# A change to a kernel

A Trainium2 kernel in Tile. Each change is traced through the code before it is run; then its result is given, and at the end why.

## The inputs

From the reference program:

~~~python
D_MODEL = 1024
BATCH = 1
SEQ = 512
DEPTH = 2
D_FF = 2816
FFN_HALF = 0.5
DN_HEAD_DIM = 128
DN_HEADS = D_MODEL // 128
DN_WIDTH = DN_HEADS * DN_HEAD_DIM
DN_CONV = 4
DN_CHUNK = 64
SB_HEAD_DIM = 128
SB_HEADS = D_MODEL // 128
SB_WIDTH = SB_HEADS * SB_HEAD_DIM
SB_BLOCK = 128
IN_SIZES = (3 * DN_WIDTH, DN_WIDTH, DN_HEADS, DN_HEADS, SB_WIDTH, SB_WIDTH, SB_WIDTH, D_MODEL, D_MODEL)
N_IN = 4 * DN_WIDTH + 2 * DN_HEADS + 3 * SB_WIDTH + 2 * D_MODEL
RMS_EPS = 1e-6
L2_EPS = 1e-6
kernel_name = "hybrid_deltanet_stickbreaking_macaron"
_drawn_inputs = setup_inputs
def setup_inputs(seed: int = 0) -> dict:
    key = jax.random.key(seed)
    ks = jax.random.split(key, 20)
    L = DEPTH
    def dense(k, shape, fan_in):
        return jax.random.normal(k, shape, jnp.float32) * (fan_in ** -0.5)
    def gain(k, shape):
        return 1.0 + 0.1 * jax.random.normal(k, shape, jnp.float32)
    dt = jnp.exp(jax.random.uniform(ks[8], (L, DN_HEADS), jnp.float32, math.log(1e-3), math.log(1e-1)))
    return {
        "x": jax.random.normal(ks[0], (BATCH, SEQ, D_MODEL), jnp.float32),
        "ffn1_norm": gain(ks[1], (L, D_MODEL)),
        "ffn1_w_in": dense(ks[2], (L, D_MODEL, 2 * D_FF), D_MODEL),
        "ffn1_w_out": dense(ks[3], (L, D_FF, D_MODEL), D_FF),
        "mix_norm": gain(ks[4], (L, D_MODEL)),
        "w_in": dense(ks[5], (L, D_MODEL, N_IN), D_MODEL),
        "dn_conv_w": dense(ks[6], (L, DN_CONV, 3 * DN_WIDTH), DN_CONV),
        "dn_a_log": jnp.log(jax.random.uniform(ks[7], (L, DN_HEADS), jnp.float32, 1.0, 16.0)),
        "dn_dt_bias": dt + jnp.log(-jnp.expm1(-dt)),
        "dn_out_norm": gain(ks[9], (L, DN_HEAD_DIM)),
        "sb_q_norm": gain(ks[10], (L, SB_HEAD_DIM)),
        "sb_k_norm": gain(ks[11], (L, SB_HEAD_DIM)),
        "w_branch_a": dense(ks[12], (L, DN_WIDTH, D_MODEL), DN_WIDTH),
        "w_branch_b": dense(ks[13], (L, SB_WIDTH, D_MODEL), SB_WIDTH),
        "w_out": dense(ks[14], (L, D_MODEL, D_MODEL), D_MODEL),
        "ffn2_norm": gain(ks[15], (L, D_MODEL)),
        "ffn2_w_in": dense(ks[16], (L, D_MODEL, 2 * D_FF), D_MODEL),
        "ffn2_w_out": dense(ks[17], (L, D_FF, D_MODEL), D_FF),
    }
def setup_inputs(seed=0):
    import zlib
    import numpy as np
    out = dict(_drawn_inputs(seed))
    spreads = {}
    factors = {}
    for name, (base, spread) in spreads.items():
        noise = np.random.default_rng([zlib.crc32(name.encode()), seed]).standard_normal(out[name].shape)
        drawn = base * np.exp(spread * noise) if base else spread * noise
        out[name] = __import__('jax').numpy.asarray(drawn.astype(out[name].dtype))
    for name, factor in factors.items():
        out[name] = (out[name] * factor).astype(out[name].dtype)
    return out
~~~

## The kernel

This version passes the check below. Parts that the changes do not touch are left out, as marked.

~~~python
import heapq
from contextlib import ExitStack
import concourse.bass as bass
import concourse.tile as tile
from concourse import mybir
from concourse._compat import with_exitstack
F32 = mybir.dt.float32
F32R = mybir.dt.float32r
AF = mybir.ActivationFunctionType
ALU = mybir.AluOpType
AX = mybir.AxisListType
PSUM = bass.MemoryType.PSUM
P = 128
SEQ = 512
NTB = SEQ // P
D = 1024
KD = D // P
DFF = 2816
KF = DFF // P
DEPTH = 2
HEADS = 8
EPS = 1e-6
N_SB = 4 * D + 16
N_GA = N_SB + 3 * D
N_GB = N_GA + D
LEFT, RIGHT = "left", "right"
ORDER = (("D", 0), ("S", 0), ("D", 1), ("S", 1), ("D", 2), ("S", 2), ("D", 3), ("S", 3))
# ... lines 28 to 53 stand in the diff
    def both(self, *chains):
        q = [(self.t, i, c) for i, c in enumerate(chains)]
# ... lines 56 to 71 stand in the diff
        self.xop = e(tc.tile_pool(name="xop", bufs=1))
        self.wp = e(tc.tile_pool(name="wp", bufs=3))
        dram = e(tc.tile_pool(name="scr", bufs=1, space=bass.MemoryType.DRAM))
        self.scr_in = dram.tile([32, 32, 32], F32, name="scr_in")
        self.scr_out = dram.tile([32, 32, 32], F32, name="scr_out")
        self.osp = dram.tile([2, KD, P, SEQ], F32, name="osp")
        self.gsp = dram.tile([NG, P, SEQ], F32, name="gsp")
        self.xsp = dram.tile([KD, P, SEQ], F32, name="xsp")
        self.stat = e(tc.tile_pool(name="stat", bufs=1))
        self.acc = e(tc.tile_pool(name="acc", bufs=3, space=PSUM))
        self.dps = e(tc.tile_pool(name="dps", bufs=3, space=PSUM))
        self.sps = e(tc.tile_pool(name="sps", bufs=2, space=PSUM))
        self.chunks = self.weight_order(depth)
        self.raws = []
        self.parts = []
        self.r = None
# ... lines 88 to 94 left out
    def column(self, name, ap):
        nc = self.nc
        rows = ap.shape[0]
# ... lines 98 to 106 left out
    def constants(self, first):
        nc = self.nc
        self.vcol = {}
        self.ident = self.select("ident", ALU.is_equal, 0, 1, -1)
        self.ones = self.cst.tile([P, P], F32, name="ones")
        nc.gpsimd.memset(self.ones, 1.0)
        self.eps = self.cst.tile([P, 1], F32, name="eps")
        nc.gpsimd.memset(self.eps, EPS)
        self.column(*first)
    def more_constants(self, vecs, a_log, dt_bias):
        nc = self.nc
# ... lines 118 to 124 stand in the diff
        nc.gpsimd.memset(self.i0, 1.0)
        for q in range(4):
# ... lines 127 to 133 stand in the diff
        nc.scalar.dma_start(row[:, n:2 * n], dt_bias.rearrange("(o l) h -> o (l h)", o=1))
        ps = self.dps.tile([P, SEQ], F32, tag="dp", name="adt_ps")
        nc.tensor.matmul(ps[:, :2 * n], self.ones[0:1, :], row, start=True, stop=True)
        self.adt = c.tile([P, 2 * n], F32, name="adt")
        nc.vector.tensor_copy(self.adt, ps[:, :2 * n])
        self.nea = c.tile([P, n], F32, name="nea")
        nc.scalar.activation(self.nea, self.adt[:, 0:n], AF.Exp)
        nc.vector.tensor_scalar(self.nea, self.nea, -1.0, None, op0=ALU.mult)
        self.sbg = c.tile([P, DEPTH], F32, name="sbg")
# ... lines 143 to 150 left out
    def load_x(self, x):
        nc = self.nc
        self.open_x()
        with self.tc.tile_pool(name="xin", bufs=1) as xin:
            half = D // 2
            toks = []
            for h in range(2):
# ... lines 158 to 160 left out
                toks.append(tt)
# ... lines 162 to 175 left out
    def after_x(self, k):
# ... lines 177 to 187 left out
            self.ssq = sq = self.stat.tile([P, SEQ], F32, tag="ssq", name="ssq")
        else:
            sq = self.stat.tile([P, SEQ], F32, tag="sq", bufs=4, name="sq")
        nc.scalar.activation(sq, xk, AF.Square)
        if k:
            nc.gpsimd.tensor_add(self.ssq, self.ssq, sq)
        if k == KD - 1:
            self.weave.spawn(self.finish_norm(), 2500)
    def finish_norm(self):
# ... lines 197 to 203 stand in the diff
        nc.scalar.activation(y, tmp, AF.Exp, scale=-0.5)
        nc.vector.tensor_scalar(tmp, ps, 1.0 / D, EPS, op0=ALU.mult, op1=ALU.add)
        nc.vector.tensor_mul(tmp, tmp, y)
        nc.vector.tensor_mul(tmp, tmp, y)
        nc.vector.tensor_scalar(tmp, tmp, -0.5, 1.5, op0=ALU.mult, op1=ALU.add)
        nc.vector.tensor_mul(y, y, tmp)
        self.r = y
    def need_r(self):
        self.weave.until(lambda: self.r is not None)
    def weight_order(self, depth):
# ... lines 214 to 221 left out
        for l in range(depth):
            yield from ffn(w["ffn1_in"][l], w["ffn1_out"][l])
            yield w["in"][l], 0, KD, 4 * D, P
            for kind, pr in ORDER:
                if kind == "D":
                    for h in (2 * pr, 2 * pr + 1):
                        for s in (1, 0, 2, 3):
                            yield w["in"][l], 0, KD, s * D + h * P, P
                else:
                    for s in range(3):
                        for k0 in (0, 4):
                            yield w["in"][l], k0, 4, N_SB + s * D + pr * 2 * P, 2 * P
# ... lines 234 to 238 left out
            yield from ffn(w["ffn2_in"][l], w["ffn2_out"][l])
    def fetch(self):
        c = next(self.chunks, None)
        if c is None:
            return
        src, k0, nk, c0, n = c
        raw = self.wp.tile([P, 1024 // n, n], F32, tag="raw", bufs=2, name="raw")[:, :nk, :]
        self.nc.sync.dma_start(
            raw, src[k0 * P:(k0 + nk) * P, c0:c0 + n].rearrange("(k p) n -> p k n", p=P))
        self.raws.append(raw)
    def convert(self):
        if not self.raws:
            return
        nc = self.nc
        raw = self.raws.pop(0)
        nk, n = raw.shape[1:]
        wh = self.wp.tile([P, 1024 // n, n], F32R, tag="wh", bufs=3, name="wh")[:, :nk, :]
        wl = self.wp.tile([P, 1024 // n, n], F32R, tag="wl", bufs=3, name="wl")[:, :nk, :]
        nc.scalar.activation(wh, raw, AF.Copy)
        nc.vector.tensor_tensor(wl, raw, wh.bitcast(F32), op=ALU.subtract)
        self.parts.append((wh, wl))
    def feed(self, n):
        self.fetch()
    def next_weights(self):
# ... lines 263 to 265 left out
            self.convert()
            self.fetch()
        return self.parts.pop(0)
    def ahead(self):
        self.convert()
        self.fetch()
    def mm3(self, ps, w, x, start, stop):
        nc = self.nc
# ... lines 274 to 280 stand in the diff
        for u in range(units):
            wh, wl = self.next_weights()
            ps = self.acc.tile([P, SEQ], F32, tag="acc", name="pf")
            last = KD if units == 1 else KD - 1
            for k in range(last):
                self.mm3(ps, (wh[:, k, :], wl[:, k, :]), (xh[k], xl[k]), k == 0, k == KD - 1)
                if k == 1:
                    self.ahead()
            ws.append((wh, wl))
            pss.append(ps)
# ... lines 291 to 295 left out
    def proj_tm(self):
        nc = self.nc
        out = [self.acc.tile([P, 2, 256], F32, tag="acc", name="pt") for _ in range(2)]
        for k0 in (0, 4):
            wh, wl = self.next_weights()
            for a in range(2):
                for b in range(2):
                    ts = slice((2 * a + b) * P, (2 * a + b + 1) * P)
                    ps = out[a][:, b, :]
                    for k in range(4):
                        st = k0 + k == 0 and b == 0
                        sp = k0 + k == KD - 1
                        xh, xl = self.xh[k0 + k][:, ts], self.xl[k0 + k][:, ts]
# ... lines 309 to 315 stand in the diff
    def ffn(self, hid, finish):
        nc = self.nc
        hh, hl = [], []
        first = self.proj(units=2)
        self.need_r()
        r = self.r
        for f in range(KF):
            pg = self.proj() if f else first[0]
# ... lines 324 to 327 left out
            pu = self.proj() if f else first[1]
# ... lines 329 to 333 left out
            hh.append(h)
            hl.append(l)
        for n in range(KD):
            ps = self.acc.tile([P, SEQ], F32, tag="acc", name="po")
# ... lines 338 to 355 left out
    def token_scalars(self, l, pb):
        nc = self.nc
        m = self.mx
        ba = m.tile([16, SEQ], F32, tag="cb", bufs=2, name="ba")
        nc.vector.tensor_mul(ba, pb[:16, :], self.r[:16, :])
        ps = self.dps.tile([P, SEQ], F32, tag="dp", name="rc_ps")
        for b in range(NTB):
            nc.tensor.transpose(ps[:, b * P:(b + 1) * P], self.r[:, b * P:(b + 1) * P], self.ident)
        self.rc = m.tile([P, NTB], F32, name="rc")
        nc.vector.tensor_copy(self.rc, ps.rearrange("p (b i) -> p b i", i=P)[:, :, 0])
        self.rr = m.tile([P, NTB, 4], F32, name="rr")
# ... lines 367 to 377 stand in the diff
        self.beta = m.tile(sh, F32, name="beta")
        nc.scalar.activation(self.beta, bt[:, :, 0:8], AF.Sigmoid)
        y = m.tile(sh, F32, name="ts_y")
        a = m.tile(sh, F32, name="ts_a")
        e = m.tile(sh, F32, name="ts_e")
        s = m.tile(sh, F32, name="ts_s")
        s2 = m.tile(sh, F32, name="ts_s2")
        L8 = DEPTH * HEADS
        dtb = self.adt[:, L8 + l * HEADS:L8 + (l + 1) * HEADS].unsqueeze(1).to_broadcast(sh)
        nea = self.nea[:, l * HEADS:(l + 1) * HEADS].unsqueeze(1).to_broadcast(sh)
# ... lines 388 to 394 stand in the diff
        nc.vector.tensor_mul(s2, s, s)
        nc.vector.tensor_scalar(a, s2, 2.0 / 17, 2.0 / 15, op0=ALU.mult, op1=ALU.add)
        for n in (13, 11, 9, 7, 5, 3, 1):
            nc.vector.tensor_mul(a, a, s2)
            nc.vector.tensor_scalar(a, a, 2.0 / n, None, op0=ALU.add)
        nc.vector.tensor_mul(a, a, s)
# ... lines 401 to 407 stand in the diff
        nc.tensor.matmul(pg[:, 1, :], self.ones, gf, start=True, stop=True)
        gg = m.tile([P, 2, NTB, HEADS], F32, name="gg")
        nc.vector.tensor_copy(gg.rearrange("p a b h -> p a (b h)"), pg)
        self.eg = m.tile([P, 2, NTB, HEADS], F32, name="eg")
        nc.scalar.activation(self.eg, gg, AF.Exp)
        self.neg = m.tile(sh, F32, name="neg")
        nc.vector.tensor_scalar(self.neg, self.eg[:, 0], -1.0, None, op0=ALU.mult)
        self.wl_ = m.tile(sh, F32, name="wl_")
# ... lines 416 to 422 stand in the diff
        nc.gpsimd.memset(cb[:, 0:3], 0.0)
        nc.vector.tensor_mul(cb[:, 3:], ps, self.r)
        cw = [self.vcol["conv"][:, l * 96 + t * 24 + ch:l * 96 + t * 24 + ch + 1] for t in range(4)]
        nc.scalar.activation(out, cb[:, 0:SEQ], AF.Copy, scale=cw[0])
        for t in range(1, 4):
            nc.vector.scalar_tensor_tensor(out, cb[:, t:t + SEQ], cw[t], out, op0=ALU.mult, op1=ALU.add)
    def dn_pair(self, l, pr, ready=()):
        nc = self.nc
        qkv = self.mx.tile([P, 2, 4, SEQ], F32, tag="qkv", bufs=2, name="qkv")
        ready = list(ready)
        for hh in range(2):
            h = 2 * pr + hh
            for i, s in enumerate((1, 0, 2)):
                ps = ready.pop(0) if ready else self.proj()
                self.conv(ps, l, s * 8 + h, qkv[:, hh, i, :])
            nc.vector.tensor_mul(qkv[:, hh, 3, :], self.proj(), self.r)
        self.weave.spawn(self.dn_chain(l, pr, qkv), 1500)
# ... lines 440 to 451 stand in the diff
            yield from self.dn_stage1(st)
        yield from self.dn_inverse(pair)
        yield from self.weave.both(*[self.dn_levels(st) for st in pair])
        yield from self.weave.both(*[self.dn_recur(st) for st in pair])
        yield from self.weave.both(*[self.dn_out(st, l) for st in pair])
    def col(self, t, h):
        return t[:, :, h]
    def bc(self, ap):
        return ap.unsqueeze(2).to_broadcast([P, NTB, P])
    def dn_stage1(self, st):
# ... lines 462 to 466 left out
                                self.bc(self.col(self.g, h)), op=ALU.mult)
        sc = m.tile([P, 8, 2 * NTB], F32, tag="dsc", bufs=3, name="dsc")
        nk, y, t = sc[:, 0], sc[:, 1], sc[:, 2]
        for w in (1, 0):
            pk = self.dps.tile([P, NTB, P], F32, tag="dp", name="pk")
            for b in range(NTB):
                nc.tensor.transpose(pk[:, b, :], qk[:, w, b * P:(b + 1) * P], self.ident)
            sq = self.stat.tile([P, SEQ], F32, tag="sq", bufs=4, name="sq")
# ... lines 475 to 490 stand in the diff
        nc.vector.tensor_mul(wg, gam, self.col(self.wl_, h))
        nc.vector.tensor_scalar(rq, y[:, 4:8], P ** -0.5, None, op0=ALU.mult)
        nc.gpsimd.affine_select(out=e, in_=e, compare_op=ALU.is_ge, fill=0.0, base=0,
                                pattern=[[0, NTB], [1, P]], channel_multiplier=-1)
# ... lines 495 to 507 stand in the diff
            pq = self.dps.tile([P, 2, 2, P], F32, tag="dp", name="pq")
            for bb in range(2):
                b = 2 * b2 + bb
                nc.tensor.matmul(pq[:, bb], qk[:, 0, b * P:(b + 1) * P], qk[:, :, b * P:(b + 1) * P],
                                 start=True, stop=True)
            es = e[:, 2 * b2:2 * b2 + 2, :]
# ... lines 514 to 520 stand in the diff
        for b in range(4):
            dst = self.scr_in[hh * 16:hh * 16 + 16].rearrange("(c b) j i -> b j c i", b=4)[b]
            nc.sync.dma_start(dst, lt[32 * b:32 * b + 32, :, 32 * b:32 * b + 32])
        st.update(sc=sc, kw=kw, vr=vr, lt=lt, at=at, rq=rq)
# ... lines 525 to 531 stand in the diff
        t = m.tile([P, 8, 32], F32, tag="it", bufs=1, name="it")
        nc.vector.tensor_copy(t, self.i0)
        for st in pair:
            hh, lt = st["h"] % 2, st["lt"]
            for j in (0, 64):
# ... lines 537 to 550 stand in the diff
        for st in pair:
            hh = st["h"] % 2
            tt = m.tile([P, NTB, P], F32, tag="tt", bufs=2, name="tt")
# ... lines 554 to 571 stand in the diff
            for b in range(NTB):
# ... lines 573 to 583 stand in the diff
                    nc.tensor.matmul(pn[:, b, :], tt[:, b, :], p1[:, b, :], start=True, stop=True)
# ... lines 585 to 594 stand in the diff
        h = st["h"]
        for b in range(NTB):
            ts = slice(b * P, (b + 1) * P)
            first, last = b == 0, b == NTB - 1
            if not first:
                pa = self.dps.tile([P, 2, P], F32, tag="dp", name="pa")
                nc.tensor.matmul(pa[:, 0, :], st["qk"][:, 0, ts], st["s"], start=True, stop=True)
                nc.tensor.matmul(pa[:, 1, :], st["qk"][:, 1, ts], st["s"], start=True, stop=True)
                rhs = m.tile([P, P], F32, tag="rhs", bufs=2, name="rhs")
                nc.vector.scalar_tensor_tensor(rhs, pa[:, 0, :], self.neg[:, b, h:h + 1], st["vr"][:, b, :],
# ... lines 605 to 618 stand in the diff
            nc.tensor.matmul(po[:, 0, :], st["at"][:, b, :], y, start=True, stop=True)
            if not last:
                s = m.tile([P, P], F32, tag=f"s{h % 2}", bufs=2, name="s")
                if first:
                    nc.vector.tensor_copy(s, po[:, 1, :])
                else:
                    nc.vector.scalar_tensor_tensor(s, st["s"], self.eg[:, 1, b, h:h + 1], po[:, 1, :],
                                                   op0=ALU.mult, op1=ALU.add)
                st["s"] = s
            if first:
# ... lines 629 to 635 stand in the diff
        h, o, sc, rq = st["h"], st["vr"], st["sc"], st["rq"]
# ... lines 637 to 659 stand in the diff
        m = self.mx
        raws = []
        ss = m.tile([P, NTB, 4], F32, tag="sbss", bufs=1, name="sbss")
        for w in range(2):
            pts = self.proj_tm()
            raw = m.tile([P, NTB, 256], F32, tag=f"raw{w}", bufs=1, name="sraw")
            for a in range(2):
                rv = raw[:, 2 * a:2 * a + 2, :]
                sq = self.stat.tile([P, 2, 2, P], F32, tag="sq", bufs=4, name="sbsq")
                for b in range(2):
                    for hh in range(2):
                        nc.scalar.activation(sq[:, b, hh, :], pts[a][:, b, hh * P:(hh + 1) * P], AF.Square,
                                             accum_out=ss[:, 2 * a + b, 2 * w + hh:2 * w + hh + 1])
                nc.vector.tensor_copy(rv, pts[a])
            raws.append(raw)
        st = dict(v=None)
        self.weave.spawn(self.sb_chain(l, pr, raws, ss, st), 1500)
        pts = self.proj_tm()
        vh = m.tile([P, NTB, 256], F32R, tag="vh", bufs=1, name="vh")
        vl = m.tile([P, NTB, 256], F32R, tag="vl", bufs=1, name="vl")
        for b in range(NTB):
            src = pts[b // 2][:, b % 2, :]
            rc = self.rc[:, b:b + 1]
            nc.scalar.activation(vh[:, b, :], src, AF.Copy, scale=rc)
            nc.vector.scalar_tensor_tensor(vl[:, b, :], src, rc, vh[:, b, :].bitcast(F32),
                                           op0=ALU.mult, op1=ALU.subtract)
        st["v"] = vh, vl
    def sb_chain(self, l, pr, raws, ss, st):
        nc = self.nc
        m = self.mx
        v = m.tile([P, NTB, 4], F32, tag="sbv", bufs=1, name="sbv")
        y = m.tile([P, NTB, 4], F32, tag="sby", bufs=1, name="sby")
# ... lines 692 to 701 stand in the diff
                    v = raws[w][:, b, hh * P:(hh + 1) * P]
                    s = y[:, b, 2 * w + hh:2 * w + hh + 1]
                    if w == 0:
# ... lines 705 to 711 stand in the diff
        m = self.mx
        cs = slice(hh * P, (hh + 1) * P)
        fm = []
        for w in range(2):
            ps = self.sps.tile([P, SEQ], F32, tag="sp", name="qk_ps")
            for b in range(NTB):
                nc.tensor.transpose(ps[:, b * P:(b + 1) * P], raws[w][:, b, cs], self.ident)
            hi = m.tile([P, SEQ], F32R, tag=f"qkh{w}", bufs=1, name="qkh")
            lo = m.tile([P, SEQ], F32R, tag=f"qkl{w}", bufs=1, name="qkl")
            g = (self.sbg if w == 0 else self.vcol["sbk"])[:, l:l + 1]
# ... lines 722 to 733 stand in the diff
            ps = self.sps.tile([P, SEQ], F32, tag="sp", name="at_ps")
            o = first
            for j, b0 in blocks:
                for b in range(b0, NTB):
                    nc.tensor.transpose(ps[:, o:o + P], a[b][:, j * P:(j + 1) * P], self.ident)
                    o += P
            if i == 0:
                hi, lo = self.ah3
            else:
                hi = m.tile([P, o], F32R, tag=f"ah{i}", bufs=1, name="ah")
                lo = m.tile([P, o], F32R, tag=f"al{i}", bufs=1, name="al")
# ... lines 745 to 751 stand in the diff
            cols = slice(c0, c0 + SEQ - t0)
            v_h, v_l = vh[:, j, cs], vl[:, j, cs]
            dst = po[:, t0:]
# ... lines 755 to 773 stand in the diff
            dst = ps[:, c0:c0 + w]
# ... lines 775 to 781 stand in the diff
        s = m.tile([P, wd], F32, tag=f"s_{g}", bufs=1, name="sbs")
# ... lines 783 to 789 stand in the diff
            v = t[:, keys - P:keys - P + len(grp) * P]
# ... lines 791 to 808 stand in the diff
        lo = pool.tile([P, SEQ], F32R, tag=tag + "l", bufs=KD, name="spl_")
        nc.scalar.activation(hi, src, AF.Copy)
        nc.vector.tensor_tensor(lo, src, hi.bitcast(F32), op=ALU.subtract)
        return hi, lo
    def gate(self, n):
        nc = self.nc
        t = self.stat.tile([P, SEQ], F32, tag="gt", bufs=2, name="gt")
# ... lines 816 to 826 stand in the diff
        self.nc.scalar.activation(t, t, AF.Sigmoid)
        return t
    def mixer(self, l, gain_next):
        nc, tc = self.nc, self.tc
        gates = 0
        with tc.tile_pool(name="mx", bufs=1, reuse_waits="tile") as self.mx:
            m = self.mx
            self.ct = [m.tile([P, NTB, P], F32, name=f"ct{hh}") for hh in range(2)]
# ... lines 835 to 840 left out
            first = self.proj(units=2)
            self.need_r()
            self.weave.spawn(self.token_scalars(l, first[0]), 500)
            for kind, pr in ORDER:
                if kind == "S":
                    self.sb_pair(l, pr)
                else:
                    self.dn_pair(l, pr, first[1:])
                    first = ()
            while gates < NG - TAIL:
                self.gate(gates)
                gates += 1
            while self.weave.q:
                self.weave.step()
        with tc.tile_pool(name="mg", bufs=1, reuse_waits="tile") as mg:
            oa, ob = [], []
            self.weave.spawn(self.branch(mg, 0, oa))
            while gates < NG:
                self.gate(gates)
                gates += 1
            self.weave.until(lambda: len(oa) == HEADS)
            oa = [[p[i] for p in oa] for i in range(2)]
            self.weave.spawn(self.branch(mg, 1, ob))
            m = []
            for n in range(KD):
                g = self.load_gate(mg, n)
                t = mg.tile([P, SEQ], F32, name=f"m{n}")
                nc.vector.tensor_mul(t, self.proj(oa), g)
                m.append(t)
            self.weave.until(lambda: len(ob) == HEADS)
# ... lines 871 to 875 left out
            for n in range(KD):
                g = self.load_gate(mg, KD + n)
                nc.vector.tensor_mul(g, self.proj(ob), g)
                nc.gpsimd.tensor_add(m[n], m[n], g)
                ms.append(self.split(mg, m[n], "oa"))
            ms = [[p[i] for p in ms] for i in range(2)]
            self.begin_norm(gain_next)
            first = self.proj(ms, units=2)
            for n in range(KD):
                po = first[n] if n < 2 else self.proj(ms)
# ... lines 886 to 896 left out
def hybrid_trunk(ctx, tc, x, ffn1_norm, ffn1_w_in, ffn1_w_out, mix_norm, w_in, dn_conv_w, dn_a_log,
# ... lines 898 to 910 left out
    T.weave.spawn(T.more_constants([
# ... lines 912 to 915 left out
    for l in range(depth):
# ... lines 917 to 924 left out
        with tc.tile_pool(name="hid", bufs=1, reuse_waits="tile") as hid:
# ... lines 926 to 928 left out
        with tc.tile_pool(name="hid", bufs=1, reuse_waits="tile") as hid:
# ... lines 930 to 933 left out
def kernel(**inputs):
# ... lines 935 to 937 left out
    from concourse import mybir as _mybir
    from concourse.bass_utils import run_bass_kernel_spmd as _run
    nc = _bacc.Bacc("TRN2", target_bir_lowering=False, num_devices=1)
    arrays, args = {}, []
    for name in _INS:
        a = _np.ascontiguousarray(inputs[name])
        if a.dtype.kind in "iu":
            a = a.astype(_np.int64)
        arrays[f"in_{name}_dram"] = a
        args.append(nc.dram_tensor(f"in_{name}_dram", a.shape, _mybir.dt.from_np(a.dtype), kind="ExternalInput").ap())
    for i, (shape, dtype) in enumerate(_OUTS):
        dt = _mybir.dt.from_np(_np.dtype(dtype))
        args.append(nc.dram_tensor(f"out_{i}_dram", shape, dt, kind="ExternalOutput").ap())
    with _tile.TileContext(nc) as tc:
        hybrid_trunk(tc, *args)
# ... lines 953 to 955 left out
~~~

## The check

Each version is built for the chip and then run in the instruction-level simulator with its race detector on. The run must end, and the outputs must be finite and agree with the reference within bounds. A version can fail by a data race, a semaphore race, a deadlock, NaN or inf, wrong values, a read of memory that it has not written, or a refusal by the build. The simulator fills memory that was never written with NaN and refuses most reads of bytes that still belong to an earlier tile. Tile gives a tile its slot at its first write; tiles of one tag take their slots in the order in which the code first writes them, while other ready work may be reordered; a deadlock over slots is found when the kernel is built. The race detector takes semaphore waits and drains, with what follows from them, as order. Queue order serves between TensorE's matmuls and transposes, except in the row-tile case below; on another engine it does not order a compute instruction's write after an earlier compute instruction's read, whatever the distance. It also counts as data races, when nothing orders them, two engines on one PSUM bank and 32-partition quadrant, reads included; two matmuls from different row tiles of one tiling mode into one bank and quadrant; and two Pool instructions in which different Q7 cores both read or both write the same 16 partitions, the cores being counted from each operand's start partition. A wait on an engine's compute instruction covers its earlier compute instructions. Most reads of SBUF or PSUM bytes last written under another tensor's name are refused, padding included.

## Change 1, to the kernel above

~~~diff
--- before.py
+++ after.py
@@ -28,26 +28,47 @@
 NG = 2 * KD
 TAIL = 5
 OUT_SPLIT = ((0, 8), (8, 8), (16, 6))
-MM = 215.0
 class Weave:
-    def __init__(self):
+    COST = {"tensor": (0, 0.42), "vector": (90, 1.04), "scalar": (110, 0.84), "gpsimd": (120, 1.3)}
+    HOP = 120.0
+    def __init__(self, nc):
         self.t = 0.0
+        self.cur = 0.0
+        self.free = dict.fromkeys(("vector", "scalar", "gpsimd"), 0.0)
         self.q = []
         self.n = 0
+        for name in self.COST:
+            setattr(self, name, Engine(self, name, getattr(nc, name)))
+        self.sync = nc.sync
+    def charge(self, engine, op, sizes, args):
+        fixed, per = self.COST[engine]
+        n = max(sizes)
+        if engine == "tensor":
+            if op == "transpose":
+                ns = 0.84 * P
+            else:
+                ns = per * sizes[2] * (1 if args[1].dtype == F32R else 4)
+            self.t += ns
+            self.cur = max(self.cur, self.t)
+            return
+        if engine == "gpsimd" and op.startswith("tensor_t"):
+            per = 2.1
+        start = max(self.cur + self.HOP, self.free[engine])
+        self.cur = self.free[engine] = start + fixed + per * n
     def spawn(self, chain, delay=0.0):
         self.n += 1
-        heapq.heappush(self.q, (self.t + delay, self.n, chain))
+        heapq.heappush(self.q, (max(self.t, self.cur) + delay, self.n, chain))
     def step(self):
         ready, n, chain = heapq.heappop(self.q)
-        self.t = max(self.t, ready)
-        r = next(chain, None)
-        if r is not None:
-            self.t += r[0]
-            heapq.heappush(self.q, (self.t + r[1], n, chain))
-    def tick(self, ns):
-        self.t += ns
+        self.cur = self.t = max(self.t, ready)
+        extra = next(chain, None)
+        if extra is not None:
+            heapq.heappush(self.q, (max(self.t, self.cur) + extra, n, chain))
+        self.cur = self.t
+    def tick(self):
         while self.q and self.q[0][0] <= self.t:
             self.step()
+        self.cur = self.t
     def until(self, done):
         while not done():
             self.step()
@@ -56,16 +77,34 @@
         while q:
             ready, i, c = heapq.heappop(q)
             if ready > self.t:
-                yield 0, ready - self.t
-            r = next(c, None)
-            if r is not None:
-                yield r[0], 0
-                heapq.heappush(q, (self.t + r[1], i, c))
+                self.cur = self.t
+                yield ready - self.t
+            self.cur = self.t
+            extra = next(c, None)
+            if extra is not None:
+                heapq.heappush(q, (max(self.t, self.cur) + extra, i, c))
+class Engine:
+    def __init__(self, weave, name, engine):
+        self.weave, self.name, self.engine = weave, name, engine
+    def __getattr__(self, op):
+        f = getattr(self.engine, op)
+        if op in ("dma_start", "preload_act_table_set"):
+            return f
+        def run(*args, **kw):
+            aps = [a for a in list(args) + list(kw.values()) if hasattr(a, "shape")]
+            sizes = []
+            for a in aps:
+                n = 1
+                for d in a.shape[1:]:
+                    n *= d
+                sizes.append(n)
+            self.weave.charge(self.name, op, sizes, aps)
+            return f(*args, **kw)
+        return run
 class Trunk:
     def __init__(self, ctx, tc, depth, w):
         self.tc = tc
-        self.nc = tc.nc
-        self.weave = Weave()
+        self.nc = self.weave = Weave(tc.nc)
         self.w = w
         e = ctx.enter_context
         self.cst = e(tc.tile_pool(name="cst", bufs=1))
@@ -118,7 +157,7 @@
         c = self.cst
         for name, ap in vecs:
             self.column(name, ap)
-            yield 100, 2000
+            yield 2000
         self.m_gt = self.select("m_gt", ALU.is_gt, 0, 1, -1)
         self.m_le = self.select("m_le", ALU.is_ge, 0, -1, 1)
         self.i0 = c.tile([P, 8, 32], F32, name="i0")
@@ -127,7 +166,7 @@
             v = self.i0[32 * q:32 * q + 32]
             nc.gpsimd.affine_select(out=v, in_=v, compare_op=ALU.is_equal, fill=0.0, base=-8 * q,
                                     pattern=[[-1, 8], [1, 32]], channel_multiplier=0)
-        yield 0, 2000
+        yield 2000
         n = DEPTH * HEADS
         row = c.tile([1, 2 * n], F32, name="adt_row")
         nc.scalar.dma_start(row[:, 0:n], a_log.rearrange("(o l) h -> o (l h)", o=1))
@@ -197,7 +236,7 @@
         nc = self.nc
         ps = self.dps.tile([P, SEQ], F32, tag="dp", name="ssps")
         nc.tensor.matmul(ps, self.ones, self.ssq, start=True, stop=True)
-        yield 4 * MM, 500
+        yield 0
         y = self.stat.tile([P, SEQ], F32, tag="r", name="r")
         tmp = self.stat.tile([P, SEQ], F32, tag="sq", bufs=4, name="rtmp")
         nc.scalar.activation(tmp, ps, AF.Ln, scale=1.0 / D, bias=self.eps[:, 0:1])
@@ -274,7 +313,7 @@
         nc.tensor.matmul(ps, w[0], x[0], start=start, stop=False)
         nc.tensor.matmul(ps, w[0], x[1], start=False, stop=False)
         nc.tensor.matmul(ps, w[1], x[0], start=False, stop=stop)
-        self.weave.tick(3 * MM)
+        self.weave.tick()
     def proj(self, xs=None, units=1):
         xh, xl = xs or (self.xh, self.xl)
         ws, pss = [], []
@@ -309,7 +348,7 @@
                         nc.tensor.matmul(ps, xh, wh[:, k, :], start=st, stop=False, skip_group_check=True)
                         nc.tensor.matmul(ps, xl, wh[:, k, :], start=False, stop=False, skip_group_check=True)
                         nc.tensor.matmul(ps, xh, wl[:, k, :], start=False, stop=sp, skip_group_check=True)
-                        self.weave.tick(1.5 * MM)
+                        self.weave.tick()
                     if (a, b) == (0, 0):
                         self.ahead()
         return out
@@ -367,11 +406,11 @@
         rr1 = m.tile([P, NTB], F32, name="rr1")
         nc.vector.scalar_tensor_tensor(rr1, self.rc, 1.0 / P, self.rc, op0=ALU.mult, op1=ALU.mult)
         nc.vector.tensor_copy(self.rr, rr1.unsqueeze(2).to_broadcast([P, NTB, 4]))
-        yield 430, 1000
+        yield 0
         pt = self.dps.tile([P, NTB, 16], F32, tag="dp", name="ba_ps")
         for b in range(NTB):
             nc.tensor.transpose(pt[:, b, :], ba[:, b * P:(b + 1) * P], self.ident[:16, :16])
-        yield 100, 500
+        yield 0
         bt = m.tile([P, NTB, 16], F32, name="bt")
         nc.vector.tensor_copy(bt, pt)
         sh = [P, NTB, HEADS]
@@ -388,7 +427,7 @@
         nc.vector.tensor_tensor(y, bt[:, :, 8:16], dtb, op=ALU.add)
         nc.vector.scalar_tensor_tensor(a, y, -1.0, y, op0=ALU.mult, op1=ALU.max)
         nc.scalar.activation(e, a, AF.Exp, scale=-1.0)
-        yield 0, 3000
+        yield 0
         nc.vector.tensor_scalar(s, e, 2.0, None, op0=ALU.add)
         nc.vector.reciprocal(s, s)
         nc.vector.tensor_mul(s, s, e)
@@ -401,7 +440,7 @@
         nc.vector.scalar_tensor_tensor(a, y, 0.0, a, op0=ALU.max, op1=ALU.add)
         self.g = m.tile(sh, F32, name="g")
         nc.vector.tensor_tensor(self.g, a, nea, op=ALU.mult)
-        yield 0, 4000
+        yield 0
         pg = self.dps.tile([P, 2, NTB * HEADS], F32, tag="dp", name="g_ps")
         gf = self.g.rearrange("p b h -> p (b h)")
         nc.tensor.matmul(pg[:, 0, :], self.m_le, gf, start=True, stop=True)
@@ -416,7 +455,7 @@
         nc.vector.tensor_sub(self.wl_, gg[:, 1], gg[:, 0])
         nc.scalar.activation(self.wl_, self.wl_, AF.Exp)
         self.scalars = True
-        yield 300, 0
+        yield 0
     def conv(self, ps, l, ch, out):
         nc = self.nc
         cb = self.mx.tile([P, SEQ + 3], F32, tag="cb", bufs=2, name="cb")
@@ -440,12 +479,12 @@
     def dn_chain(self, l, pr, qkv):
         nc = self.nc
         while not self.scalars:
-            yield 0, 1000
+            yield 1000
         for hh in range(2):
             ins = nc.scalar.activation(qkv[:, hh], qkv[:, hh], AF.Silu)
         with self.tc.high_priority(), self.tc.issue_after(ins.ins):
             nc.scalar.preload_act_table_set("natural_log_exp_and_others")
-        yield 0, 3000
+        yield 1300
         pair = [dict(h=2 * pr + hh, qk=qkv[:, hh, 0:2, :], vt=qkv[:, hh, 2, :], z=qkv[:, hh, 3, :])
                 for hh in range(2)]
         for st in pair:
@@ -475,16 +514,16 @@
             for b in range(NTB):
                 nc.scalar.activation(sq[:, b * P:(b + 1) * P], pk[:, b, :], AF.Square,
                                      accum_out=sc[:, 3, w * NTB + b:w * NTB + b + 1])
-            yield 2 * MM, 1000
+            yield 0
         pd = self.dps.tile([P, NTB, P], F32, tag="dp", name="pd")
         nc.tensor.matmul(pd, self.m_gt, nt, start=True, stop=True)
-        yield 4 * MM, 700
+        yield 0
         e = self.stat.tile([P, NTB, P], F32, tag="sq", bufs=4, name="e")
         nc.scalar.activation(e, pd, AF.Exp)
         nc.vector.tensor_scalar(nk, sc[:, 3], EPS, None, op0=ALU.add)
         self.small_rsqrt(y, nk, t)
         rki, gam, wg, rq = sc[:, 3, 0:4], sc[:, 4, 0:4], sc[:, 5, 0:4], sc[:, 6, 0:4]
-        yield 0, 1200
+        yield 0
         nc.vector.tensor_mul(rki, nk[:, 0:4], y[:, 0:4])
         nc.vector.tensor_mul(gam, y[:, 0:4], y[:, 0:4])
         nc.vector.tensor_mul(gam, gam, self.col(self.beta, h))
@@ -495,13 +534,13 @@
         nc.gpsimd.tensor_tensor(e, e, self.bc(gam), op=ALU.mult)
         kw = m.tile([P, NTB, P], F32, tag="kw", bufs=2, name="kw")
         nc.vector.tensor_tensor(kw, pk, self.bc(wg), op=ALU.mult)
-        yield 0, 500
+        yield 0
         pv = self.dps.tile([P, NTB, P], F32, tag="dp", name="pv")
         for b in range(NTB):
             nc.tensor.transpose(pv[:, b, :], vt[:, b * P:(b + 1) * P], self.ident)
         vr = m.tile([P, NTB, P], F32, tag="vr", bufs=2, name="vr")
         nc.vector.tensor_tensor(vr, pv, self.bc(rki), op=ALU.mult)
-        yield 2 * MM, 1000
+        yield 0
         lt = m.tile([P, NTB, P], F32, tag="lt", bufs=2, name="lt")
         at = m.tile([P, NTB, P], F32, tag="at", bufs=2, name="at")
         for b2 in range(2):
@@ -514,7 +553,7 @@
             nc.vector.scalar_tensor_tensor(lt[:, 2 * b2:2 * b2 + 2, :], pq[:, :, 0, :], -1.0, es,
                                            op0=ALU.mult, op1=ALU.mult)
             nc.vector.tensor_tensor(at[:, 2 * b2:2 * b2 + 2, :], pq[:, :, 1, :], es, op=ALU.mult)
-            yield 4 * MM, 700
+            yield 0
         nc.gpsimd.affine_select(out=lt, in_=lt, compare_op=ALU.not_equal, fill=1.0, base=0,
                                 pattern=[[0, NTB], [1, P]], channel_multiplier=-1)
         hh = h % 2
@@ -525,7 +564,7 @@
     def dn_inverse(self, pair):
         nc = self.nc
         m = self.mx
-        yield 0, 2500
+        yield 2500
         x = m.tile([P, 32, 32], F32, tag="ix", bufs=1, name="ix")
         for q in range(4):
             nc.sync.dma_start(x[32 * q:32 * q + 32], self.scr_in)
@@ -537,14 +576,14 @@
                 nc.gpsimd.tensor_copy(self.ct[hh][j:j + 32, :, j + 32:j + 64], lt[j:j + 32, :, j + 32:j + 64])
             nc.gpsimd.memset(lt[0:64, :, 0:64], 0.0)
             nc.gpsimd.memset(lt[64:128], 0.0)
-        yield 0, 2500
+        yield 2500
         for i in range(1, 32):
             tmp = m.tile([P, 8, 32], F32, tag="itmp", bufs=1, name="itmp")
             nc.vector.tensor_tensor(
                 tmp[:, :, :i + 1], t[:, :, :i + 1],
                 x[:, :i + 1, i].unsqueeze(1).to_broadcast([P, 8, i + 1]), op=ALU.mult)
             nc.vector.tensor_reduce(t[:, :, i], tmp[:, :, :i + 1], axis=AX.X, op=ALU.add)
-            yield 0, 250 + 16 * i
+            yield 0
         for q in range(4):
             nc.sync.dma_start(self.scr_out[:, 8 * q:8 * q + 8, :], t[32 * q:32 * q + 32])
         tns = m.tile([P, 2, NTB, P], F32, tag="ix", bufs=1, name="tn")
@@ -554,18 +593,18 @@
             nc.gpsimd.memset(tt, 0.0)
             st["tn"] = tns[:, hh]
             st["tt"] = tt
-        yield 0, 2500
+        yield 2500
         for st in pair:
             hh, tt = st["h"] % 2, st["tt"]
             for b in range(4):
                 s = self.scr_out[hh * 16:hh * 16 + 16].rearrange("(c b) j i -> b j c i", b=4)[b]
                 nc.sync.dma_start(tt[32 * b:32 * b + 32, :, 32 * b:32 * b + 32], s)
-        yield 0, 3000
+        yield 3000
     def dn_levels(self, st):
         nc = self.nc
         tt, tn = st["tt"], st["tn"]
         nc.vector.transpose(tn.rearrange("p b i -> p (b i)"), tt.rearrange("p b i -> p (b i)"))
-        yield 0, 700
+        yield 0
         mk = [P, NTB, P]
         for lev, c in enumerate((self.ct[st["h"] % 2], st["lt"])):
             pp = self.dps.tile(mk, F32, tag="dp", name="pp")
@@ -573,11 +612,11 @@
                 nc.tensor.matmul(pp[:, b, :], c[:, b, :], tn[:, b, :], start=True, stop=True)
             p1 = self.stat.tile(mk, F32, tag="sq", bufs=4, name="p1")
             nc.scalar.copy(p1, pp)
-            yield 4 * MM, 900
+            yield 0
             pt = self.dps.tile(mk, F32, tag="dp", name="pt_")
             for b in range(NTB):
                 nc.tensor.matmul(pt[:, b, :], p1[:, b, :], tt[:, b, :], start=True, stop=True)
-            yield 4 * MM, 0
+            yield 0
             if lev == 0:
                 pn = self.dps.tile(mk, F32, tag="dp", name="pn")
                 for b in range(NTB):
@@ -585,10 +624,10 @@
                 for j in (0, 64):
                     nc.vector.tensor_copy(tn[j + 32:j + 64, :, j:j + 32], pn[j + 32:j + 64, :, j:j + 32])
                     nc.vector.tensor_copy(tt[j:j + 32, :, j + 32:j + 64], pt[j:j + 32, :, j + 32:j + 64])
-                yield 4 * MM, 900
+                yield 0
             else:
                 nc.vector.tensor_copy(tt[0:64, :, 64:128], pt[0:64, :, 64:128])
-                yield 0, 600
+                yield 0
     def dn_recur(self, st):
         nc = self.nc
         m = self.mx
@@ -605,14 +644,14 @@
                                                op0=ALU.mult, op1=ALU.add)
                 qs = m.tile([P, P], F32, tag="qs", bufs=2, name="qs")
                 nc.scalar.activation(qs, pa[:, 1, :], AF.Copy, scale=self.eg[:, 0, b, h:h + 1])
-                yield 2 * MM, 700
+                yield 0
             else:
                 rhs = st["vr"][:, 0, :]
             py = self.dps.tile([P, P], F32, tag="dp", name="py")
             nc.tensor.matmul(py, st["tt"][:, b, :], rhs, start=True, stop=True)
             y = m.tile([P, P], F32, tag="y", bufs=2, name="y")
             nc.scalar.copy(y, py)
-            yield MM, 700
+            yield 0
             po = self.dps.tile([P, 2, P], F32, tag="dp", name="po_")
             if not last:
                 nc.tensor.matmul(po[:, 1, :], st["kw"][:, b, :], y, start=True, stop=True)
@@ -629,7 +668,7 @@
                 nc.scalar.copy(st["vr"][:, b, :], po[:, 0, :])
             else:
                 nc.vector.tensor_add(st["vr"][:, b, :], po[:, 0, :], qs)
-            yield 2 * MM, 700
+            yield 0
     def dn_out(self, st, l):
         nc = self.nc
         m = self.mx
@@ -637,23 +676,23 @@
         sq = self.stat.tile([P, NTB, P], F32, tag="sq", bufs=4, name="osq")
         nc.scalar.activation(sq, o, AF.Square)
         ss, y, t, v = sc[:, 0, 0:4], sc[:, 1, 0:4], sc[:, 2, 0:4], sc[:, 7, 0:4]
-        yield 0, 700
+        yield 0
         nc.vector.tensor_reduce(ss, sq, axis=AX.X, op=ALU.add)
         nc.vector.tensor_mul(v, ss, rq)
         nc.vector.tensor_mul(v, v, rq)
         nc.vector.tensor_scalar(v, v, 1.0 / P, EPS, op0=ALU.mult, op1=ALU.add)
-        yield 0, 700
+        yield 0
         self.small_rsqrt(y, v, t)
         nc.vector.tensor_mul(y, y, rq)
         nc.vector.tensor_tensor(o, o, self.bc(y), op=ALU.mult)
-        yield 0, 2500
+        yield 0
         po = self.dps.tile([P, SEQ], F32, tag="dp", name="oT")
         for b in range(NTB):
             nc.tensor.transpose(po[:, b * P:(b + 1) * P], o[:, b, :], self.ident)
         oa = m.tile([P, SEQ], F32, tag="oa", bufs=1, name="oa")
         nc.vector.scalar_tensor_tensor(oa, po, self.vcol["dno"][:, l:l + 1], st["z"], op0=ALU.mult, op1=ALU.mult)
         nc.sync.dma_start(self.osp[0, h], oa)
-        yield 2 * MM, 0
+        yield 0
     SBG = (((3, 0, 512),), ((2, 0, 384),), ((1, 0, 256), (0, 256, 128)))
     def sb_pair(self, l, pr):
         nc = self.nc
@@ -692,10 +731,10 @@
         t = m.tile([P, NTB, 4], F32, tag="sbt", bufs=1, name="sbt")
         nc.vector.tensor_mul(v, ss, self.rr)
         nc.vector.tensor_scalar(v, v, EPS, None, op0=ALU.add)
-        yield 0, 500
+        yield 0
         self.small_rsqrt(y, v, t)
         nc.vector.tensor_tensor(y, y, self.rc.unsqueeze(2).to_broadcast([P, NTB, 4]), op=ALU.mult)
-        yield 0, 2000
+        yield 0
         for hh in range(2):
             for w in range(2):
                 for b in range(NTB):
@@ -705,7 +744,7 @@
                         nc.vector.tensor_scalar(v, v, s, None, op0=ALU.mult)
                     else:
                         nc.scalar.activation(v, v, AF.Copy, scale=s)
-            yield 0, 1500
+            yield 0
             yield from self.sb_head(l, pr * 2 + hh, hh, raws, st)
     def sb_head(self, l, h, hh, raws, st):
         nc = self.nc
@@ -722,12 +761,12 @@
             nc.scalar.activation(hi, ps, AF.Copy, scale=g)
             nc.vector.scalar_tensor_tensor(lo, ps, g, hi.bitcast(F32), op0=ALU.mult, op1=ALU.subtract)
             fm.append((hi, lo))
-            yield 2 * MM, 0
-        yield 0, 1500
+            yield 0
+        yield 0
         a, free = {}, []
         yield from self.weave.both(*[self.sb_weights(g, grp, fm, a, free) for g, grp in enumerate(self.SBG)])
         while st["v"] is None:
-            yield 0, 1000
+            yield 1000
         vh, vl = st["v"]
         po = None
         for i, (first, blocks) in enumerate(((P, ((3, 3), (2, 2))), (0, ((1, 1),)), (0, ((0, 0),)))):
@@ -745,7 +784,7 @@
             nc.scalar.activation(hi[:, first:o], ps[:, first:o], AF.Copy)
             nc.vector.tensor_tensor(lo[:, first:o], ps[:, first:o], hi[:, first:o].bitcast(F32), op=ALU.subtract)
             fm.append((hi, lo))
-            yield (o - first) / P * 0.5 * MM, 0 if i < 2 else 1500
+            yield 0
         po = self.sps.tile([P, SEQ], F32, tag="sp", name="sbo_ps")
         for n, (j, t0, src, c0) in enumerate(((3, 256, 2, 0), (2, 256, 2, 256), (1, 128, 3, 0), (0, 0, 4, 0))):
             hi, lo = fm[src]
@@ -755,19 +794,18 @@
             nc.tensor.matmul(dst, v_h, hi[:, cols], start=n == 0, stop=False, skip_group_check=True)
             nc.tensor.matmul(dst, v_h, lo[:, cols], start=False, stop=False, skip_group_check=True)
             nc.tensor.matmul(dst, v_l, hi[:, cols], start=False, stop=n == 3, skip_group_check=True)
-            yield 3 * MM * (SEQ - t0) / SEQ, 0
+            yield 0
         ob = m.tile([P, SEQ], F32, tag="ob", bufs=1, name="ob")
         nc.scalar.copy(ob, po)
         nc.sync.dma_start(self.osp[1, h], ob)
-        yield 0, 1000
+        yield 0
     def sb_weights(self, g, grp, fm, a, free):
         nc = self.nc
         m = self.mx
         (qh, ql), (kh, kl) = fm[:2]
         while g == 2 and not free:
-            yield 0, 300
+            yield 300
         ps = self.sps.tile([P, SEQ], F32, tag="sp", name="z_ps")
-        pe = 0
         for n, (b, c0, keys) in enumerate(grp):
             w = max(keys, 256)
             bs = slice(b * P, (b + 1) * P)
@@ -775,7 +813,6 @@
             nc.tensor.matmul(dst, qh[:, bs], kh[:, :w], start=n == 0, stop=False, skip_group_check=True)
             nc.tensor.matmul(dst, qh[:, bs], kl[:, :w], start=False, stop=False, skip_group_check=True)
             nc.tensor.matmul(dst, ql[:, bs], kh[:, :w], start=False, stop=True, skip_group_check=True)
-            pe += 3 * MM * w / SEQ
         wd = sum(keys for _, _, keys in grp)
         z = ps[:, :wd]
         u = m.tile([P, wd], F32, tag="u", bufs=2, name="u")
@@ -783,7 +820,7 @@
         nc.scalar.activation(u, z, AF.Abs)
         nc.scalar.activation(u, u, AF.Exp, scale=-1.0)
         nc.scalar.activation(u, u, AF.Ln, bias=1.0)
-        yield pe, 2500
+        yield 0
         nc.vector.scalar_tensor_tensor(u, z, 0.0, u, op0=ALU.max, op1=ALU.add)
         def mask(t):
             b, c0, keys = grp[0]
@@ -791,18 +828,18 @@
             nc.gpsimd.affine_select(out=v, in_=v, compare_op=ALU.is_gt, fill=0.0, base=0,
                                     pattern=[[0, len(grp)], [-1, P]], channel_multiplier=1)
         mask(u)
-        yield 0, 1200
+        yield 0
         for b, c0, keys in grp:
             nc.vector.tensor_tensor_scan(s[:, c0:c0 + keys][:, ::-1], self.ones[:, 0:1].to_broadcast([P, keys]),
                                          u[:, c0:c0 + keys][:, ::-1], 0.0, op0=ALU.mult, op1=ALU.add)
         nc.vector.tensor_tensor(s, z, s, op=ALU.subtract)
         free.append(g)
-        yield 0, 1200
+        yield 0
         nc.scalar.activation(s, s, AF.Exp)
         mask(s)
         for b, c0, keys in grp:
             a[b] = s[:, c0:c0 + keys]
-        yield 0, 1500
+        yield 0
     def split(self, pool, src, tag):
         nc = self.nc
         hi = pool.tile([P, SEQ], F32R, tag=tag + "h", bufs=KD, name="sph_")
@@ -816,11 +853,15 @@
         nc.vector.tensor_mul(t, self.proj(), self.r)
         nc.sync.dma_start(self.gsp[n], t)
     def branch(self, mg, i, out):
-        for h in range(HEADS):
-            t = mg.tile([P, SEQ], F32, tag="of", bufs=4, name="of")
-            self.nc.sync.dma_start(t, self.osp[i, h])
-            out.append(self.split(mg, t, "o" + "ab"[i]))
-            yield 0, 1500
+        ts = []
+        for h in range(HEADS + 2):
+            if h < HEADS:
+                t = mg.tile([P, SEQ], F32, tag="of", bufs=4, name="of")
+                self.nc.sync.dma_start(t, self.osp[i, h])
+                ts.append(t)
+            if h > 1:
+                out.append(self.split(mg, ts[h - 2], "o" + "ab"[i]))
+            yield 1200
     def load_gate(self, mg, n):
         t = mg.tile([P, SEQ], F32, tag="gl", bufs=3, name="gl")
         self.nc.sync.dma_start(t, self.gsp[n])
~~~

### Trace

1. The hunks in order.
 - `Weave` now takes `nc`, wraps four engines in `Engine`, passes `sync` through, and keeps modelled times `t`, `cur` and `free`. `tick` loses its argument.
 - `both` resumes chains by the new clock.
 - `Engine` charges time per call and forwards the call. `Trunk.nc` becomes the `Weave`.
 - Every printed chain yields one number instead of a pair: `more_constants`, `finish_norm`, `token_scalars`, the `dn_*` chains, the `sb_*` chains and `branch`. The `mm3` and `proj_tm` ticks drop their costs, and the `pe` sum in `sb_weights` goes.
 - `branch` loads two tiles ahead of its split (tag "of", 4 slots).
 - No shape, bank, dtype, operand or tag changes.

2. Does the wrapper forward everything faithfully? `run` returns `f(*args, **kw)`, so `ins = nc.scalar.activation(...)` still holds the instruction and `ins.ins` works. `preload_act_table_set` and `dma_start` return the raw function, so a DMA with DRAM operands is not charged. `nc.sync` is the plain engine. `Engine.__getattr__` is called only for missing names, and `weave`, `name` and `engine` are set in `__init__`, so it does not recurse. Names of `nc` used only in omitted lines cannot be judged.

3. Can `charge` raise? `max(sizes)` needs an operand with `shape`. `memset(self.ones, 1.0)` passes a tile directly; tiles take `rearrange`, `unsqueeze` and `bitcast` elsewhere in the code, so they act as access patterns. For a matmul, `aps` is (ps, w, x), so `sizes[2]` is the moving operand and `args[1].dtype` is the stationary one. Example: `mm3` gives 0.42*512 = 215 ns for F32R, three times 645, equal to the old `3 * MM`. In `proj_tm`, 3*0.42*256 = 322, equal to `1.5 * MM`. `affine_select(out=e, in_=e, ...)` finds its operands in `kw.values()`. Enums, floats and `None` have no `shape`.

4. Is a pair still yielded somewhere? In `step`, `max(...) + extra` would raise on a tuple. All printed yields of the chains are single numbers, and `both` itself now yields `ready - self.t`. `small_rsqrt` is called without `yield from`, so it is a plain call. Heap entries carry unique `n` or `i`, so two generators are never compared.

5. Is chain order inside the scheduler sound? `step` pops the earliest entry, sets `cur = t`, and runs one segment. Chains never call `proj` or `mm3`, so `tick` is not re-entered. Waiting loops (`while not self.scalars: yield 1000`, `yield 300` on `free`, `yield 1000` on `v`) still advance by positive amounts. With `yield 0`, the entry returns at `max(t, cur)`, and a chain has only finitely many such yields, so the inner loop of `tick` cannot spin for ever.

6. `branch` by hand. h=0 and h=1: load only. h=2: third load, then split of `ts[0]`. h=3: fourth load, split 1. h=4: fifth load, which needs slot 0, whose last readers are the `activation` and `tensor_tensor` of split 0, both already emitted. h=8 and h=9: splits 6 and 7, so `len(oa)` reaches 8. Last index `ts[7]`. "oah" and "oal" take 8 tiles with `bufs=KD`. The exhausted generator left in the heap returns `None` and is dropped. Branch 1 reuses "of" behind branch 0's emitted readers. No cycle arises.

7. Synchronisation of the new order: every access still goes through Tile's tracking, and no manual wait was removed. `scr_in`, `scr_out`, `osp` and `gsp` are Tile tiles, so their orders follow emission. A reader is never emitted ahead of its writer within a chain, since lines keep their places. Across chains, `self.scalars`, `st["v"]` and `free` gate as before, and `need_r` still runs until `self.r` is set. The queue is emptied before "mx" closes by `while self.weave.q: self.weave.step()`.

8. Slots when chains interleave differently: this is where emission order can matter. "sp" has 2 slots. Groups 0 and 1 of `sb_weights` take them, and group 2 waits on `free`, appended after `nc.vector.tensor_tensor(s, z, s, ...)`, the last reader of z. "u" has 2 slots and is covered by the same gate. In `dn_levels`, the two heads hold `pt` across a yield, then take `pn`: 2 + 1 = 3 of the "dp" slots, and head A's `pn` is read before its next yield. It closes for one chain.

9. Two `dn_chain`s at once: could the later one's `pk` (held until `kw`), `pv` (held until `vr`) and `pq` (held until `at`) take all three "dp" slots while the earlier chain still needs "dp" for `dn_recur`? `kw`, `vr` and `at` have 2 slots each, filled by the earlier pair, so the cycle would be real if emitted that way.
 Spacing of spawns: 8 `proj` at 5.2 us is 41, three `proj_tm` at 10.3 is 31, chain TensorE work about 37, so near 109 us.
 Chain length under the new model: SiLU 4, stage 1 about 17 per head, inverse about 39 (31 trips averaging near 0.7), levels 8, recurrence 13, output 5. That is about 103 us, plus waiting for ticks and queues, perhaps 130 to 140.
 The later chain emits its first `pq` some 24 us after its spawn, and the earlier chain would have to be at least 10 us from its end then, so about 143 us is needed.

10. Correction to step 9: those sums ignore exact queue backlog and tick rounding, so they place the overlap near, not past, the dangerous point. Overlap of the earlier `dn_out` alone blocks only `pv`: `kw` and `at` are then free, leaving two "dp" slots for `oT`. No failure is shown, and it is not excluded.

11. "sq" with 4 slots: `e` is held until the `pq` reads, two `p1` across one yield or two, `osq` across one. Even with a stalled `e`, three slots remain for the earlier chain. `dsc` has 3 slots, so a later pair's first head has its own, and the second head's waits for emitted or soon-emitted `dn_out` readers.

12. Weighing. Arithmetic and operands are untouched, so wrong values, NaN and illegal operands have no source. Races are covered by Tile. The riskiest new access is the later pair's `kw`, `vr` and `at` writes meeting the earlier pair's recurrence, which could make a slot deadlock; the modelled spacing of about 109 us against a chain of roughly 130 to 140 keeps the three blocked tiles just short of it. A pass is forecast, with deadlock as the main alternative.

Verdict before the run: it passes the check (chance of passing: 70 in 100).

### Result

The version deadlocked.

~~~text
DeadlockException: Deadlock detected!
Tile it_5542 (needed by I-5543, InstTensorCopy from kernel.py::102) is waiting for a slot of tag 'it' (without tag= or offset=, a tile's tag is its name) of pool 'mx' (bufs=1); all of that tag's slots are held by it_4142.
Tile tt_7765 (needed by I-7766, InstMemset from kernel.py::102) is waiting for a slot of tag 'tt' (without tag= or offset=, a tile's tag is its name) of pool 'mx' (bufs=2); all of that tag's slots are held by tt_7295, tt_7297.
Tile cb_4590 (needed by I-4591, InstMemset from kernel.py::102) is waiting for a slot of tag 'cb' (without tag= or offset=, a tile's tag is its name) of pool 'mx' (bufs=2); all of that tag's slots are held by cb_4488, cb_4543.
Tile sraw_4043 (needed by I-4049, InstTensorCopy from kernel.py::102) is waiting for a slot of tag 'raw0' of pool 'mx' (bufs=1); all of that tag's slots are held by sraw_3155.
Tile wh_4158 (needed by I-4160, InstActivation from kernel.py::102) is waiting for a slot of tag 'wh' (without tag= or offset=, a tile's tag is its name) of pool 'wp' (bufs=3); all of that tag's slots are held by wh_3927, wh_3989, wh_4070.
Tile pt_4057 (needed by I-4088, InstMatmult from kernel.py::102) is waiting for a slot of tag 'acc' of pool 'acc' (bufs=3); all of that tag's slots are held by pt_3913, pt_3914, pt_4056.
Tile raw_4162 (needed by I-4163, InstDMACopy from kernel.py::285) is waiting for a slot of tag 'raw' (without tag= or offset=, a tile's tag is its name) of pool 'wp' (bufs=2); all of that tag's slots are held by raw_3993, raw_4074.
If the tiles on a line above must be live at the same time, raise bufs= for their tag or give some of them another tag.
  line 992, in kernel: with _tile.TileContext(nc) as tc:
~~~

## Trying a fix

Two inversions overlap. `it_4142` is the first pair's `t`; the `tt` holders 7295 and 7297 follow its 31 trips, so `it_5542`, the next pair's, is emitted amid them. That pair's first `itmp` (bufs=1) needs `it_5542`, hence the release of `it_4142`, but the remaining first-pair `itmp` writes queue behind it. Likewise `sraw_4043` waits for `sraw_3155`. The `acc`, `wh` and `raw` lines follow. `charge` lets each `yield 0` resume at the end of an engine's backlog, so chains outlast their spacing. Longer slots would not protect the shared `ct` from early overwriting. A repair can emit each kind's previous chain fully: D before its spawn, S before new `raw` tiles; two gates do it.

~~~diff
--- before.py
+++ after.py
@@ -73,4 +73,6 @@
         while not done():
             self.step()
+    def finish(self, chain):
+        self.until(lambda: all(c is not chain for _, _, c in self.q))
     def both(self, *chains):
         q = [(self.t, i, c) for i, c in enumerate(chains)]
@@ -123,4 +125,5 @@
         self.chunks = self.weight_order(depth)
         self.raws = []
+        self.dn_live = self.sb_live = None
         self.parts = []
         self.r = None
@@ -476,5 +479,7 @@
                 self.conv(ps, l, s * 8 + h, qkv[:, hh, i, :])
             nc.vector.tensor_mul(qkv[:, hh, 3, :], self.proj(), self.r)
-        self.weave.spawn(self.dn_chain(l, pr, qkv), 1500)
+        self.weave.finish(self.dn_live)
+        self.dn_live = self.dn_chain(l, pr, qkv)
+        self.weave.spawn(self.dn_live, 1500)
     def dn_chain(self, l, pr, qkv):
         nc = self.nc
@@ -697,4 +702,5 @@
     def sb_pair(self, l, pr):
         nc = self.nc
+        self.weave.finish(self.sb_live)
         m = self.mx
         raws = []
@@ -713,5 +719,6 @@
             raws.append(raw)
         st = dict(v=None)
-        self.weave.spawn(self.sb_chain(l, pr, raws, ss, st), 1500)
+        self.sb_live = self.sb_chain(l, pr, raws, ss, st)
+        self.weave.spawn(self.sb_live, 1500)
         pts = self.proj_tm()
         vh = m.tile([P, NTB, 256], F32R, tag="vh", bufs=1, name="vh")
~~~

At most one D chain and one S chain are now live, so `it`, `itmp`, `ct`, `raw0` and `sp` never see two pairs interleaved. Within one pair `dp` holds two tiles plus one transient and `sq` at most two. The gates cannot spin: `st["v"]` is set when `sb_pair` returns, and `token_scalars` is in the queue. No space is added. The remaining risk is a slot order in left-out lines that the overlap hid. Chance of passing: 83 in 100.

The patched version passed the check.

The pass bears out that overlapping chains were the fault, and no run tests the two gates apart; the patched version was not run on a chip. The patch cures the fault. It orders a little more than needed, since a later chain's part of stage 1 before `kw` could still overlap the earlier chain's `dn_recur`. Past that point the later `pk`, `pv` and `pq` could hold all three "dp" slots. The S wait could stand after the first `proj_tm()`. "the first pair's `t`" is unproven: the message shows only an earlier pair. "likely" marks the guessed `sp` edge. The `itmp` wait is not in the message either: it is inferred from `it_4142` still being held, and the ids show only that `it_5542` was emitted before the earlier pair's `tt` tiles.

## Why change 1 failed

The deciding rule is given in the check: tiles of one tag are first written in the order in which the code writes them. So two instances of a chain must not alternate their first writes in a tag where the newer one's tile comes first but cannot be written until the older gets a later tile of that tag, or cannot be freed until then while no other slot of the tag is free. Before the change no printed line forbade the overlap either; that version passed, so the fixed delays of its yields presumably kept successive pairs apart where it mattered.

On a chip. The build stops while the instructions are being ordered, so no program exists and nothing reaches a chip.

The trace in hindsight. Step 9 asked the right question but tested it only on the three "dp" slots with `kw`, `vr` and `at`, and steps 9 to 12 closed it by comparing estimated times (about 109 us spacing against 130 to 140 us chains). Those numbers already say that successive DN chains overlap. Step 10 admitted that the failure was "not excluded", but it took the ignored queue backlog as a reason to place the overlap "near, not past" the danger. In `charge` a call starts no earlier than `self.free[engine]`, so a backlog lengthens the segments between yields and points the other way. The ids go against steps 10 and 12: `it_5542` comes after its own pair's stage 1 and before `tt_7295`, so that stage 1 was emitted ahead of the earlier pair's `dn_levels`, and the "dp" order that step 9 feared was emitted too, though the message does not list it. Step 11 counted free "sq" slots but not their order: a free slot does not help the earlier chain's `p1` while `sq` and `e` tiles of the later chain, written before it in the code, are still stalled.

No step checked the one-slot `it`, `itmp` and `ix`, nor `self.ct`, against two chains. Step 8 closed "sp" "for one chain"; two SB chains over `raw0`, `raw1`, `qkh0` and `sbss`, each with one slot, were not visited. The printed `bufs=1` and the ungated `spawn` calls would have shown it.

The gates that step 7 names do stand as before, but none of them guards `self.ct[hh]`, which is one shared tile. The second inverse's copies into it stand in the same segment as its `t`, with no yield between, so they were likely emitted before the first chain's `dn_levels` reads it, which would then get the wrong pair's data (not run). Step 12's claim that wrong values "have no source" falls with it. The patched version removes this too, since it spawns a DN chain only after the previous one is fully emitted.

To carry over. When a change alters when generator chains are emitted, list every shared tile, and every tag in which two instances both write tiles, even one with free slots. Then find the line that keeps the second instance's tiles from being emitted ahead of the tiles and reads that the first still needs; a time estimate is not such a line.
